# A change to a kernel

A Trainium2 kernel in Tile. Each change is traced through the code before it is run; then its result is given, and at the end why.

## The inputs

From the reference program:

~~~python
D_MODEL = 1024
BATCH = 1
SEQ = 256
DEPTH = 1
HEAD_DIM = 64
SWA_Q_HEADS = 8
SWA_KV_HEADS = 2
SWA_GROUP = SWA_Q_HEADS // SWA_KV_HEADS
WINDOW = 128
FOX_HEADS = 4
MLA_HEADS = 4
MLA_Q_RANK = 256
MLA_KV_RANK = 128
MLA_NOPE_DIM = 64
MLA_ROPE_DIM = 32
MLA_V_DIM = 64
ROPE_THETA = 10000.0
REL_BUCKETS = 32
REL_MAX_DIST = 128
D_FF = 2816
CONV_WIDTH = 3
Q_BLOCK = 128
EPS = 1e-6
NEG_INF = -1e30
SWA_WIDTH = SWA_Q_HEADS * HEAD_DIM
FOX_WIDTH = FOX_HEADS * HEAD_DIM
MLA_WIDTH = MLA_HEADS * MLA_V_DIM
MIX_WIDTH = SWA_WIDTH + FOX_WIDTH + MLA_WIDTH
SWA_COLS = (SWA_Q_HEADS + 2 * SWA_KV_HEADS) * HEAD_DIM
FOX_COLS = 3 * FOX_HEADS * HEAD_DIM + FOX_HEADS
MLA_COLS = MLA_Q_RANK + MLA_KV_RANK + MLA_ROPE_DIM
IN_COLS = SWA_COLS + FOX_COLS + MLA_COLS
MLA_QK_DIM = MLA_NOPE_DIM + MLA_ROPE_DIM
GLA_HEADS = 4
GLA_DK = 64
GLA_DV = 128
GLA_KEY_W = GLA_HEADS * GLA_DK
GLA_VAL_W = GLA_HEADS * GLA_DV
GLA_GATE_RANK = 16
GLA_GATE_NORMALIZER = 16.0
GLA_CHUNK = 64
def setup_inputs(seed=0):
    out = dict(first_inputs(seed))
    for name, value in second_inputs(seed + 1).items():
        if name != "x":
            out[name + "_2"] = value
    return out
def setup_inputs(seed=0):
    import zlib
    import numpy as np
    out = dict(_drawn_inputs(seed))
    spreads = {}
    factors = {'swa_sinks': 3.383,
     'b_alpha_2': 4.084,
     'gla_norm_g_2': 3.243,
     'pool_scale_2': 3.422,
     'b_router_group_2': 17.685,
     'b_router_expert_2': 27.131,
     'norm2_g_2': 2.881}
    for name, (base, spread) in spreads.items():
        noise = np.random.default_rng([zlib.crc32(name.encode()), seed]).standard_normal(out[name].shape)
        drawn = base * np.exp(spread * noise) if base else spread * noise
        out[name] = __import__('jax').numpy.asarray(drawn.astype(out[name].dtype))
    for name, factor in factors.items():
        out[name] = (out[name] * factor).astype(out[name].dtype)
    return out
~~~

## The kernel

This version passes the check below. Parts that the changes do not touch are left out, as marked.

~~~python
from contextlib import ExitStack
import numpy as np
import concourse.bass as bass
import concourse.tile as tile
from concourse import mybir
from concourse._compat import with_exitstack
F32 = mybir.dt.float32
F32R = mybir.dt.float32r
BF16 = mybir.dt.bfloat16
I32 = mybir.dt.int32
ACTF = mybir.ActivationFunctionType
ALU = mybir.AluOpType
AX = mybir.AxisListType
# ... lines 14 to 16 left out
NA = 4
NC_ = 6
def constants():
# ... lines 20 to 34 left out
    oh = np.zeros((32, 384), f)
# ... lines 36 to 65 left out
        for tt in range(256):
# ... lines 67 to 75 left out
class Slot:
    def __init__(self, pool):
        self.pool, self.kept = pool, None
    def take(self, keep=False):
        t = self.kept or self.pool.tile([128, 2048], F32, name="raw", tag="raw")
        if keep:
            self.kept = t
        return t
@with_exitstack
def emit(ctx, tc, I, C, out, dump=None, stop=None):
    nc = tc.nc
    act, dve, pool, pe, sp = nc.scalar, nc.vector, nc.gpsimd, nc.tensor, nc.sync
    dump = dump or (lambda *a: None)
    const = ctx.enter_context(tc.tile_pool(name="const", bufs=1))
    xp = ctx.enter_context(tc.tile_pool(name="xp", bufs=1))
    gb = ctx.enter_context(tc.tile_pool(name="gb", bufs=2))
    sm = ctx.enter_context(tc.tile_pool(name="sm", bufs=4))
    ring = ctx.enter_context(tc.tile_pool(name="ring", bufs=NA))
# ... lines 94 to 97 left out
    yp = dense.enter_context(tc.tile_pool(name="yp", bufs=1))
# ... lines 99 to 107 left out
    def mm(o, l, r, start, stop_, **kw):
        last_mm[0] = pe.matmul(o, lhsT=l, rhs=r, start=start, stop=stop_, **kw)
    def dma(o, i, eng=None):
        (eng or sp).dma_start(out=o, in_=i)
# ... lines 112 to 127 left out
    def tk(t):
        return slice(t * 128, (t + 1) * 128)
    plan, rings = [], []
    ready = {}
    free = [Slot(ring) for _ in range(NA)]
    def open_ring(st, n, **kw):
        i = len(rings)
        rings.append(i)
        p = st.enter_context(tc.tile_pool(name=f"ring{i}", bufs=n, **kw))
        free.extend(Slot(p) for _ in range(n))
        pump(n)
    def add_load(key, parts, second=(), keep=False):
        plan.append((key, parts, second, keep))
    def pump(n=1):
        rest = []
        for _ in range(n):
            if not plan:
                break
            key, parts, second, keep = plan.pop(0)
            slot = free.pop(0)
            ready[key] = slot.take(keep), slot
            fill(key, parts)
            rest.append((key, second))
            while plan and plan[0][0] in ready:
                fill(*plan.pop(0)[:2])
        for r_ in rest:
            fill(*r_)
    def fill(key, parts):
        for f_, src in parts:
# ... lines 157 to 161 left out
    def drop(*keys):
        for k in keys:
            free.append(ready.pop(k)[1])
        pump(len(keys))
    turns, own, srcs = [0], [0], [spl, spl, spl, lent]
    def split(views, p=None):
        if p is None:
            p = srcs[turns[0] % len(srcs)]
            turns[0] += 1
        if p is lent:
            w = p.tile([128, 2048], F32R, name="wHL", tag="raw")
            H, L = w[:, 0:1024], w[:, 1024:2048]
        elif callable(p):
            H, L = p()
        else:
            i = own[0] % 3 if p is spl else ""
            own[0] += p is spl
            H, L = [p.tile([128, 1024], F32R, name="w" + q, tag=f"w{q}{i}") for q in "HL"]
        for f_, raw in views:
            hv, lv = f_(H), f_(L)
            act.activation(out=hv, in_=raw, func=ACTF.Copy)
            dve.tensor_tensor(out=lv, in0=raw, in1=hv.bitcast(F32), op=ALU.subtract)
        return H, L
    def split_view(raw, a, b, p=None):
        return split([(lambda t: v3(t, a, b), raw)], p)
    def split_act(o, src, **kw):
        act.activation(out=o[0], in_=src, func=ACTF.Copy)
        last_low[0] = dve.tensor_tensor(out=o[1], in0=src, in1=o[0].bitcast(F32), op=ALU.subtract)
    def proj_b(ps, HL, hT, a, b, c0=0, m=128):
        Hv, Lv = (t if len(t.shape) == 3 else v3(t, a, b) for t in HL)
        hH, hL = hT
        for k in range(a):
            for i, (w, h) in enumerate(((Hv, hH), (Hv, hL), (Lv, hH))):
                mm(ps, w[:, k, c0:c0 + m], h[:, k, :], k == 0 and i == 0, k == a - 1 and i == 2)
    def proj_a(ps, wv, hk, first, last):
        (wH, wL), (aH, aL) = wv, hk
        for i, (a_, w) in enumerate(((aH, wH), (aL, wH), (aH, wL))):
            mm(ps, a_, w, first and i == 0, last and i == 2)
    def feed(units, side=None, per=1, ahead=3):
        q = []
        n = 0
        for i in range(len(units)):
            while n < len(units) and n <= i + (ahead(i) if callable(ahead) else ahead):
                q.append(units[n][0]())
                n += 1
            units[i][1](q.pop(0))
            step(side, per)
    def step(side, n=1):
        if side is not None:
            for _ in range(n):
                if next(side, None) is None:
                    return
    def drain(side):
        for _ in side:
            pass
    def rr(*gens):
        gens = list(gens)
        while gens:
            for g_ in list(gens):
                if next(g_, None) is None:
# ... lines 222 to 229 left out
    def unit_b(key, view, a, b, hT, evac, last=False, c0=0, m=128):
        def prep():
            HL = split_view(view(take(key)), a, b)
            if last:
# ... lines 234 to 240 left out
    def units_a(key, n, hT, evac, hold=False):
# ... lines 242 to 249 left out
        def mk(i, u):
# ... lines 251 to 255 left out
            def run(HL):
                if not bs:
                    bs.extend(acc2())
                one(0, i, u, HL)
                held.append((i, u, HL))
# ... lines 261 to 266 left out
    def units_rows(keys, aT, ys, tail, spare={}, mid=None, order=()):
        n = 2 * len(keys)
        held = []
        def one(c, t, HL, hfs, last):
            for hf in hfs:
                s_ = slice(hf * 512, (hf + 1) * 512)
                proj_a(ys[t][hf], (HL[0][:, s_], HL[1][:, s_]), aT(c, t), c == 0, last)
        def mk(c):
# ... lines 275 to 280 left out
            def run(HL):
                one(c, 0, HL, (0, 1), c == n - 1)
                held.append((c, HL))
                if mid and c == n - 1:
                    mid()
                if c < n - tail or c == n - 1:
                    HLs = dict(held)
                    for o_ in c == n - 1 and order or [(c_, (0, 1), c_ == n - 1) for c_, _ in held]:
                        if callable(o_):
                            o_()
                        else:
                            one(o_[0], 1, HLs[o_[0]], o_[1], o_[2])
# ... lines 293 to 295 left out
    last_pow, last_sq, last_v = [None], [None], [None]
    def rstd(ss, n, scale=1.0):
        v = sm.tile([128, 8], F32, name="rsv", tag="rsv")
        r = sm.tile([128, 8], F32, name="rsr", tag="rsr")
        last_v[0] = dve.tensor_scalar(out=v[:, :n], in0=ss, scalar1=scale, scalar2=1e-6,
                                      op0=ALU.mult, op1=ALU.add)
        pool.tensor_tensor(out=r[:, :n], in0=v[:, :n], in1=mhalf[:, :n], op=ALU.pow)
        return r
    def diag_rows(o, r, n):
        dve.tensor_tensor(out=o, in0=ident[:, None, :].to_broadcast([128, n, 128]),
                          in1=r[:, 0:n, None].to_broadcast([128, n, 128]), op=ALU.mult)
    def rstd_halves(h0, h1, dve_half, by_sqrt=False):
        s = sm.tile([128, 2], F32, name="ssq", tag="ssq")
        j = yp.tile([128, 512], BF16, name="junk", tag="junk")
        act.activation(out=j, in_=h0, func=ACTF.Square, scale=1.0 / 32, accum_out=s[:, 0:1])
        if dve_half:
            dve.tensor_tensor_reduce(out=yp.tile([128, 1024], F32, name="yg", tag="yg")[:, 0:512], in0=h1, in1=h1,
                                     op0=ALU.mult, op1=ALU.add, scale=1.0 / 1024, scalar=0.0, accum_out=s[:, 1:2])
        else:
            last_sq[0] = act.activation(out=j, in_=h1, func=ACTF.Square, scale=1.0 / 32, accum_out=s[:, 1:2])
        v = sm.tile([128, 8], F32, name="rsv", tag="rsv")
        r = sm.tile([128, 8], F32, name="rsr", tag="rsr")
        last_v[0] = last_pow[0] = dve.tensor_scalar(out=v[:, 0:1], in0=s[:, 0:1], scalar1=s[:, 1:2], scalar2=1e-6,
                                                    op0=ALU.add, op1=ALU.add)
        if by_sqrt:
            act.activation(out=r[:, 1:2], in_=v[:, 0:1], func=ACTF.Sqrt)
# ... lines 322 to 324 left out
            dve.tensor_scalar(out=r[:, 4:5], in0=r[:, 3:4], scalar1=-0.5, scalar2=1.5, op0=ALU.mult, op1=ALU.add)
# ... lines 326 to 329 left out
    def gain_rows(ap, eng=None):
        g = gb.tile([128, 1024], F32, name="gain", tag="gain")
        dma(g, bcast_rows(ap, 1024), eng or pool)
        return [g[:, 0:512], g[:, 512:1024]]
    def norm_to_hT(t, g, hT):
        r = rstd_halves(x[:, t, 0:512], x[:, t, 512:1024], False)
        for q in range(2):
# ... lines 337 to 340 left out
            for i in range(4):
                pe.transpose(b[:, tk(i)], xs[:, tk(i)], ident)
            split_act([h[:, 4 * q:4 * q + 4, tk(t)] for h in hT], v3(b, 4, 128))
    def first_norm(t):
        h0, h1 = x[:, t, 0:512], x[:, t, 512:1024]
        r = rstd_halves(h0, h1, t == 0, True)
        for q in range(2):
# ... lines 348 to 350 left out
            for i in range(4):
                last_mm[0] = pe.transpose(b[:, tk(i)], xs[:, tk(i)], ident)
            for i in range(4):
                k = 4 * q + i
                act.mul(hT[0][:, k, tk(t)], b[:, tk(i)], g_col[:, k:k + 1])
                dve.scalar_tensor_tensor(out=hT[1][:, k, tk(t)], in0=b[:, tk(i)], scalar=g_col[:, k:k + 1],
                                         in1=hT[0][:, k, tk(t)].bitcast(F32), op0=ALU.mult, op1=ALU.subtract)
    def post(y, t, g):
        r = rstd_halves(y[0], y[1], False)
        with tc.issue_after(last_v[0].ins):
# ... lines 361 to 363 left out
        for q in range(2):
            s_ = slice(q * 512, (q + 1) * 512)
            dve.scalar_tensor_tensor(out=x[:, t, s_], in0=y[q], scalar=r[:, 0:1], in1=x[:, t, s_],
                                     op0=ALU.mult, op1=ALU.add)
        yield 1
    def slot_hT():
        return [hp2.tile([128, 8, 256], F32R, name="h" + q, tag="raw") for q in "HL"]
    def new_hT(p):
        return [p.tile([128, 8, 256], F32R, name="h" + q, tag="h" + q, bufs=1) for q in "HL"]
    def cload(name, shape, dt=F32, eng=None, p=const):
# ... lines 374 to 380 stand in the diff
    dma(g_col, I["attn_pre_norm"].rearrange("o (k p) -> p (o k)", p=128), act)
    ident = cload("ident", [128, 128], eng=act)
    table("sqrt_and_others")
    mhalf = const.tile([128, 8], F32, name="mhalf")
    dve.memset(mhalf, -0.5)
    two = sm.tile([128, 8], F32, name="rsr", tag="rsr")
# ... lines 387 to 428 left out
    def branch_loads(j):
        cs = slice(256 * j, 256 * j + 256)
# ... lines 431 to 439 left out
    pieces = [(slice(512 * h + a, 512 * h + b), h, slice(a, b))
              for h, a, b in ((0, 0, 512), (1, 0, 256), (1, 256, 512))]
    def expert_loads(b):
        whole = b != 2
        for nm in ("w_exp_gate_2", "w_exp_up_2"):
            for e in range(4 * b, 4 * b + 4):
                src = I[nm][0, e].rearrange("(p k) f -> p k f", k=8)
                halves = [[(lambda t, k=k: v3(t, 8, 256)[:, k, :], src[:, k, :])]
                          for k in (slice(0, 4), slice(4, 8))]
                if whole:
                    add_load((nm, e), [(lambda t: v3(t, 8, 256), src)], keep=True)
                else:
                    add_load((nm, e), *halves, keep=True)
        for s_ in [p_[0] for p_ in pieces] if b == 7 else [slice(0, 1024)]:
            for e in range(4 * b, 4 * b + 4):
                src = I["w_exp_down_2"][0, e].rearrange("(p c) n -> p c n", c=2)
                rows = [slice(0, 1), slice(1, 2)] if b == 1 else [slice(0, 2)]
                add_load(("ed", e), *[[(lambda t, c=c, s_=s_: v3(t, 2, 1024)[:, c, s_], src[:, c, s_])] for c in rows],
                         keep=True)
    for b_ in range(8):
        expert_loads(b_)
    pump(NA)
# ... lines 462 to 470 left out
    ap_ctx = ctx.enter_context(ExitStack())
    ab = ap_ctx.enter_context(tc.tile_pool(name="ab", bufs=1))
    sx = ap_ctx.enter_context(tc.tile_pool(name="sx", bufs=2))
# ... lines 474 to 487 left out
    def bias_rows():
        b = bank()
        mm(b[0:8, 0:384], relb, oh_rel, True, True)
        dve.tensor_tensor(out=neg_rel, in0=b[0:8, 0:384], in1=neg_rel, op=ALU.add)
# ... lines 492 to 522 left out
    def k_evac(ps):
        for g in range(2):
            for r in range(2):
                (act.copy if r else dve.tensor_copy)(kT[64 * r:64 * r + 64, g, :], ps[64 * g:64 * g + 64, :])
    def cols_unit(key, i, c, evac):
        return unit_b((key, i), lambda r: v3(r, 8, 256)[:, :, tk(c)], 8, 128, hT, evac, c == 1)
    def vf_evac(t, ps):
        dve.tensor_tensor(out=fz[:, t, :], in0=ps[:, 384:388], in1=fbB, op=ALU.add)
        act.copy(vf[:, t, :], ps[:, 0:384])
    units = (units_a("vf", 388, hT, vf_evac, True)
             + [unit_b(("sk", 0), lambda r: v3(r, 8, 128), 8, 128, hT, k_evac, True)]
             + [cols_unit("sq", c // 2, c % 2, lambda ps, c=c: act.mul(qT[:, c, :], ps, 0.125)) for c in range(4)])
    feed(units[:6] + [then(bias_rows)] + units[6:])
    b = bank()
    pe.transpose(b[:, 0:vr], vt[0:vr, :], ident[0:vr, 0:vr])
    for i in range(2):
        pe.transpose(b[:, 32 + 88 * i:120 + 88 * i], cv[:, i, :], ident[0:88, 0:88])
# ... lines 540 to 547 left out
    def exps(S, nk, nm, l):
        for i in range(4):
            act.activation(out=S[:, i, :nk], in_=S[:, i, :nk], func=ACTF.Exp,
                           bias=nm[:, i:i + 1], accum_out=l[:, i:i + 1])
            if i % 2:
                yield 1
    def transpose_p(P, kt, eng):
        b = bank()
        for i in range(4):
            pe.transpose(b[:, tk(i)], P[:, i, tk(kt)], ident)
        pt = sx.tile([128, 512], F32, name="pt", tag="pt", bufs=5)
        (act.copy if eng else dve.tensor_copy)(pt, b)
        return pt
    def finish(n, ob, c0, nh, l):
# ... lines 562 to 565 left out
        dve.tensor_tensor(out=v3(o, nh, 64), in0=v3(ob, nh, 64),
                          in1=r_[:, 0:nh, None].to_broadcast([128, nh, 64]), op=ALU.mult)
        st = sx.tile([128, 1], F32, name="st1", tag="st1", bufs=4)
        j = yp.tile([128, 512], BF16, name="junk", tag="junk")
        act.activation(out=j[:, 0:w], in_=o[:, 0:w], func=ACTF.Square, accum_out=st, scale=float(w ** -0.5))
        yield 1
        rs = rstd(st, 1)
        g_ = g_mix[c0 // 4][:, 128 * (c0 % 4):128 * (c0 % 4) + w]
        dve.scalar_tensor_tensor(out=o[:, 0:w], in0=o[:, 0:w], scalar=rs[:, 0:1], in1=g_, op0=ALU.mult, op1=ALU.mult)
        b = bank()
        for i in range(nh // 2):
            pe.transpose(b[:, tk(i)], o[:, tk(i)], ident)
        split_act([h[:, c0:c0 + nh // 2, tk(n)] for h in mT], v3(b, nh // 2, 128))
        yield 1
    def swa(n):
        nk = 128 * (n + 1)
        per = 512 // nk
        m, l, nm, es = small("m8"), small("l8"), small("nm8"), small("es8")
        Ss = [s_tile(), s_tile()]
        for c0 in range(0, 4, per):
            for par in range(2):
# ... lines 587 to 589 left out
                for i in range(per):
                    c = c0 + i
                    mm(bv[:, i, :], qT[r0:r0 + 64, c, tk(n)], kT[r0:r0 + 64, c // 2, 0:nk], True, True)
# ... lines 593 to 691 left out
    def latents(t, c_):
# ... lines 693 to 695 left out
        act.activation(out=j[:, 256:384], in_=c_[:, 256:384], func=ACTF.Square, accum_out=st[:, 1:2],
                       scale=float(128 ** -0.5))
        rs = rstd(st, 2)
# ... lines 699 to 756 left out
    side = rr(swa_all, gate_steps, mla)
# ... lines 758 to 761 left out
    side = rr(swa_all, fox, mla)
    while swa_all.gi_frame and next(side, None):
        pass
    side = rr(mla, fox)
    if stop == "attn":
        drain(side)
# ... lines 768 to 786 left out
    drain(side)
    ap_ctx.close()
    h_ctx.close()
    open_ring(ctx, 2, side="right")
# ... lines 791 to 803 left out
    def conv(i, j, ps):
# ... lines 805 to 808 left out
        act.activation(out=u[:, i, :], in_=ps, func=ACTF.Identity,
                       scale=convp[:, 2, jj:jj + 1], bias=convp[:, 3, jj:jj + 1])
# ... lines 811 to 833 left out
        HL = split_view(v3(take(("gv", c // 2)), 4, 512)[:, 2 * (c % 2):2 * (c % 2) + 2, :], 2, 512, gvp)
# ... lines 835 to 865 left out
        for jj, i, kh, HL in pieces1:
# ... lines 867 to 967 left out
    def qk_unit(key, d2, sc, c):
        return unit_b((key, 0), lambda r: v3(r, 8, 256)[:, :, tk(c)], 8, 128, hT,
                      lambda ps: act.mul(d2[:, c, :], ps, sc), c == 1)
    def r_evac(h, ps):
        sg_ = bm1.tile([128, 2, 256], F32, name="mg", tag="mg", bufs=1)[:, 0]
        act.activation(out=sg_, in_=ps, func=ACTF.Sigmoid)
# ... lines 974 to 976 left out
    def gla():
        b = bank()
        for t in range(2):
            mm(b[:, t * 256:(t + 1) * 256], aT[:, tk(t)], wal, True, True)
# ... lines 981 to 983 left out
        act.activation(out=lt, in_=zv, func=ACTF.Abs)
        act.activation(out=lt, in_=lt, func=ACTF.Exp, scale=-1.0)
        act.activation(out=lt, in_=lt, func=ACTF.Ln, bias=1.0)
        yield 1
        dve.scalar_tensor_tensor(out=la, in0=zv, scalar=0.0, in1=lt, op0=ALU.min, op1=ALU.subtract)
# ... lines 989 to 991 left out
        for c in range(2):
            for t in range(2):
                mm(bv[:, c, tk(t)], la[:, t, tk(c)], tri2, True, True)
# ... lines 995 to 997 left out
        for c in range(2):
            for n in range(4):
                act.activation(out=ke[:, c, n * 64:(n + 1) * 64], in_=bv[:, c, n * 64:(n + 1) * 64],
                               func=ACTF.Exp, scale=-1.0, bias=bl[:, c, n:n + 1])
        yield 1
        eb = bt("eb", [128, 2, 256])
        act.activation(out=eb, in_=bv, func=ACTF.Exp)
        dve.tensor_tensor(out=ke, in0=ke, in1=kT2, op=ALU.mult)
        enb = bt("enb", [128, 2, 256], tag="t2b")
        act.activation(out=enb, in_=bv, func=ACTF.Exp, scale=-1.0)
        yield 1
        b = bank()
        for t in range(2):
            for c in range(2):
                o = (t * 2 + c) * 128
                pe.transpose(b[:, o:o + 128], ke[:, c, tk(t)], ident)
        kend = bt("kend", [128, 2, 256], tag="t2a")
        act.copy(kend, v3(b, 2, 256))
# ... lines 1016 to 1020 left out
        for n in range(3):
            t, r0 = n // 2, 64 * (n % 2)
            b = bank()
            for h in range(4):
                mm(b[64 * (h % 2):64 * (h % 2) + 64, tk(h // 2)],
                   kend[r0:r0 + 64, t, h * 64:(h + 1) * 64], v2[r0:r0 + 64, t, tk(h)],
                   True, True, skip_group_check=True)
# ... lines 1028 to 1030 left out
            else:
                for c in range(2):
                    dve.scalar_tensor_tensor(out=S[:, c, :], in0=st_[n][:, c, :],
                                             scalar=eb[:, c, 64 * n + 63:64 * n + 64],
                                             in1=b[:, tk(c)], op0=ALU.mult, op1=ALU.add)
            st_.append(S)
# ... lines 1037 to 1039 left out
        for par in range(2):
# ... lines 1041 to 1043 left out
            for t in range(2):
                for c in range(2):
                    mm(b4[:, t, c, :], kd[r0:r0 + 64, c, tk(t)], qd[r0:r0 + 64, c, tk(t)], True, True)
            sc = bt("sc", [128, 4, 128], tag=("t2a", "t2b")[par])
            last_pow[0] = pool.memset(sc, 0.0)
            dve.copy_predicated(out=sc, mask=gmask[:, None, :].to_broadcast([128, 4, 128]), data=v3(b, 4, 128))
            scs.append(sc)
            yield 1
        sq2 = bt("sq2", [128, 2, 2, 256], tag="t4")
        for par in range(2):
            r0 = 64 * par
            ob = bank()
            for c in range(2):
                h = 2 * c + par
                for t in range(2):
                    mm(ob[:, c * 256 + t * 128:c * 256 + t * 128 + 128], v2[:, t, tk(h)],
                       scs[par][:, 2 * t + c, :], True, False)
                    ns = [n for n in (2 * t, 2 * t + 1) if n > 0]
                    for n in ns:
                        mm(ob[:, c * 256 + n * 64:c * 256 + n * 64 + 64], st_[n][r0:r0 + 64, c, :],
                           qd[r0:r0 + 64, c, n * 64:(n + 1) * 64], False, n == ns[-1])
            dve.tensor_copy(out=oT2[:, par], in_=v3(ob, 2, 256))
            act.activation(out=sq2[:, par], in_=v3(ob, 2, 256), func=ACTF.Square)
            yield 1
        b = bank()
        for i in range(8):
            mm(b[:, i:i + 1], sq2[:, i // 4, i // 2 % 2, tk(i % 2)], ones[:, 0:1], True, True)
# ... lines 1071 to 1073 left out
        for par in range(2):
            b = bank()
            mm(b, ones, dg[:, 4 * par:4 * par + 4, :].rearrange("p i s -> p (i s)"), True, True)
            dve.tensor_tensor(out=oT2[:, par], in0=oT2[:, par], in1=v3(b, 2, 256), op=ALU.mult)
        yield 1
        for c in range(2):
            for h in (2 * c, 2 * c + 1):
                dve.tensor_tensor(out=rT[:, h, :], in0=oT2[:, h % 2, h // 2, :], in1=rT[:, h, :], op=ALU.mult)
            split_act([o_[:, 2 * c:2 * c + 2, :] for o_ in og], rT[:, 2 * c:2 * c + 2, :])
            yield 1
    pm = [bm1.tile([128, 4, 256], F32R, name="pm" + q) for q in "HL"]
    def pooling():
        pl = bt("pl", [128, 4, 256])
        for q in range(2):
            b = bank()
            for i in range(2):
                g = 2 * q + i
                o = i * 256
                mm(b[:, o:o + 128], up[:, 0, tk(g)], band0[:, g, 0:128], True, True)
                mm(b[:, o + 128:o + 256], up[:, 1, tk(g)], band1[:, g, :], True, False)
                mm(b[:, o + 128:o + 144], up[:, 0, tk(g)], band0[:, g, 128:144], False, True)
            dve.tensor_copy(out=pl[:, 2 * q:2 * q + 2, :], in_=v3(b, 2, 256))
            yield 1
        for q in range(2):
            b = bank()
            for i in range(2):
                g = 2 * q + i
                mm(b[:, i * 256:(i + 1) * 256], pw[:, g, :], pl[:, g, :], True, True)
            for i in range(2):
                g = 2 * q + i
                ps = b[:, i * 256:(i + 1) * 256]
                act.mul(pm[0][:, g, :], ps, vec("pool_scale_2", g))
                dve.scalar_tensor_tensor(out=pm[1][:, g, :], in0=ps, scalar=vec("pool_scale_2", g),
                                         in1=pm[0][:, g, :].bitcast(F32), op0=ALU.mult, op1=ALU.subtract)
# ... lines 1108 to 1112 left out
    def gate_unit(i, m):
        def evac(ps):
            act.activation(out=(mix[m] if i else mix_tile(m))[:, i], in_=ps, func=ACTF.Sigmoid)
        return unit_b((("gg", "gp")[i], m // 2), lambda r: v3(r, 8, 256)[:, :, tk(m % 2)], 8, 128, hT,
                      evac, m % 2 == 1)
    def branch_unit(m):
# ... lines 1119 to 1123 left out
        def run(HL):
# ... lines 1125 to 1130 left out
            dve.tensor_tensor(out=mg[:, 0], in0=mg[:, 0], in1=mg[:, 1], op=ALU.add)
# ... lines 1132 to 1135 left out
    def router_loads():
        mp_ = ctx.enter_context(tc.tile_pool(name="mo", bufs=1, side="right", reuse_waits="tile"))
        tmp = gb.tile([128, 1024], F32, name="rt", tag="gain")
        used = [0]
        def T(name, shape, dt=F32):
            mo[name] = mp_.tile(shape, dt, name=name)
            return mo[name]
# ... lines 1143 to 1145 left out
            used[0] += n
            if len(shape) > 2:
                e = "abcd"[:len(shape) - 1]
                v = v.rearrange("p (%s) -> p %s" % (" ".join(e), " ".join(e)), **dict(zip(e, shape[1:])))
            mo[name] = v
            return v
# ... lines 1152 to 1158 stand in the diff
        for n, shape in (("lg", [128, 2, 36]), ("mx", [128, 2, 2]), ("e4", [128, 2, 4]), ("em", [128, 2, 32]),
                         ("ke", [128, 2, 32]), ("m8", [128, 2, 8]), ("k8", [128, 2, 8]), ("ex", [128, 2, 4]),
                         ("sc", [128, 2, 4]), ("cf", [1, 1])):
            G(n, shape)
        mo["A"] = G("A", [128, 32]).bitcast(BF16).rearrange("p (a b) -> p a b", a=2)
        wrt = G("wrt", [128, 8, 36])
        gk, brt, rev = G("gk", [128, 8]), G("brt", [128, 36]), G("rev", [128, 8])
        g2, iota, gf8 = T("g2", [128, 8]), T("iota", [128, 32]), T("gf8", [8, 128])
# ... lines 1167 to 1179 left out
        pool.tensor_tensor(out=wrt, in0=wrt, in1=gk[:, :, None].to_broadcast([128, 8, 36]), op=ALU.mult)
    work = []
    def steps(n):
        for _ in range(n):
            for g_ in list(work):
                if next(g_, None) is None:
# ... lines 1186 to 1188 left out
    def finish_gla():
# ... lines 1190 to 1194 left out
        open_ring(ctx, 6, side="right", reuse_waits="tile")
        dump("og", og[0].bitcast(F32))
    r_units, p_units = [r_unit(h) for h in range(4)], units_a("pu", 512, hT, lambda t, b: (act.copy if t else dve.tensor_copy)(up[:, t, :], b))
    gates = [gate_unit(i, m) for m in range(8) for i in range(2)]
    units = with_steps([alpha_unit()], 0) + [then(lambda: work.append(gla()))]
    units += with_steps([qk_unit("gk", kT2, 1.0, 0), qk_unit("gk", kT2, 1.0, 1), qk_unit("gq", qT2, 0.125, 0),
                         qk_unit("gq", qT2, 0.125, 1)], 1)
    units += with_steps(r_units, 1) + with_steps(p_units, 1)
    units += [then(lambda: work.append(pooling()))] + with_steps(gates[:8], 1) + [then(finish_gla)] + gates[8:]
# ... lines 1204 to 1212 stand in the diff
    def stt(o, a, sc, b, op0, op1):
        return dve.scalar_tensor_tensor(out=o, in0=a, scalar=sc, in1=b, op0=op0, op1=op1)
    def top(o, n):
        dve.tensor_reduce(out=o, in_=n, axis=AX.X, op=ALU.max)
    bc = [128, 4, 8]
    lgb, xTs = {}, {}
    def turn(t, hf):
        s_ = slice(hf * 512, (hf + 1) * 512)
        tt(x[:, t, s_], x[:, t, s_], y2[t][hf], ALU.add)
        b = bank()
        for i in range(4):
            last_mm[0] = pe.transpose(b[:, tk(i)], x[:, t, 512 * hf + 128 * i:512 * hf + 128 * i + 128], ident)
        xTs[t, hf] = yp.tile([128, 512], F32, name="xs", tag="xs", bufs=2)
        (act.copy if hf else dve.tensor_copy)(xTs[t, hf], b)
    def logits(t, hf):
        if hf == 0:
            lgb[t] = bank()
        for i in range(4):
            k = 4 * hf + i
            mm(lgb[t][:, 0:36], xTs[t, hf][:, tk(i)], mo["wrt"][:, k, :], k == 0, k == 7)
# ... lines 1233 to 1239 stand in the diff
        gm, gf = R["mx"][:, t, 0:1], R["mx"][:, t, 1:2]
        top(gm, G)
        stt(e4, G, gm, R["rev"][:, 4:8], ALU.is_ge, ALU.mult)
        top(gf, e4)
        dve.tensor_scalar(out=e4, in0=e4, scalar1=gf, scalar2=-3e38, op0=ALU.is_lt, op1=ALU.mult)
        tt(v3(em, 4, 8), e4[:, :, None].to_broadcast(bc), L, ALU.add)
        dve.max(out=m8, in_=em)
        stt(v3(ke, 4, 8), v3(em, 4, 8), m8[:, 1:2], R["rev"][:, None, :].to_broadcast(bc), ALU.is_ge, ALU.mult)
        stt(ke, em, m8[:, 1:2], ke, ALU.is_gt, ALU.add)
        dve.max(out=k8, in_=ke)
        dve.tensor_scalar(out=R["A"][:, t], in0=ke, scalar1=k8[:, 1:2], scalar2=None, op0=ALU.is_ge)
    wu_ = units_rows([("wo2", i) for i in range(4)],
                     lambda c, t: (mix[c][:, 0, tk(t)], mix[c][:, 1, tk(t)]), y2, 4,
                     {5: lambda: (gb.tile([128, 1024], F32R, name="wH", tag="gain"),
                                  yp.tile([128, 1024], F32R, name="wL", tag="yg"))},
                     order=[(4, (0,), False), (4, (1,), False), (6, (0,), False), lambda: (turn(0, 0), turn(0, 1)), (5, (0,), False), (7, (0,), True), (6, (1,), False), lambda: (logits(0, 0), logits(0, 1), scale_logits(0), choose(0)), lambda: turn(1, 0), (5, (1,), False), (7, (1,), True), lambda: logits(1, 0)])
    feed(units + [then(switch)] + wu_)
# ... lines 1257 to 1264 stand in the diff
        if t:
            mm(b[:, 0:32], onesb, A[:, 0, :], True, False)
        mm(b[:, 0:32], strib, A[:, t, :], t == 0, True)
        stt(rk2[:, t], A[:, t], -1000.0, b[:, 0:32], ALU.mult, ALU.add)
        if t:
            for t_ in range(2):
                mm(b[0:1, 64:96], onesb[:, 0:1], A[:, t_, :], t_ == 0, t_ == 1)
            rb.append(b)
    def count(b):
        cf = R["cf"]
        top(cf, b[0:1, 64:96])
        dve.tensor_scalar(out=cf, in0=cf, scalar1=31.0, scalar2=1.0 / 32, op0=ALU.add, op1=ALU.mult)
        dve.tensor_scalar(out=cf, in0=cf, scalar1=-0.499, scalar2=None, op0=ALU.add)
        dve.tensor_copy(out=cnt_i, in_=cf)
    def weights():
        mx, ex, sc = R["mx"], R["ex"], R["sc"]
        tt(ex, R["lg"][:, :, 0:4], mx[:, :, 0:1].to_broadcast([128, 2, 4]), ALU.subtract)
        tt(sc[:, :, 0:1], R["m8"][:, :, 1:2], R["m8"][:, :, 0:1], ALU.subtract)
        act.activation(out=ex, in_=ex, func=ACTF.Exp)
        act.activation(out=sc[:, :, 0:1], in_=sc[:, :, 0:1], func=ACTF.Exp)
        table("silu_and_others")
        dve.tensor_reduce(out=sc[:, :, 1:2], in_=ex, axis=AX.X, op=ALU.add)
        stt(sc[:, :, 2:3], sc[:, :, 0:1], 1.0, sc[:, :, 1:2], ALU.add, ALU.mult)
        dve.reciprocal(sc[:, :, 2:3], sc[:, :, 2:3])
        tt(sc[:, :, 3:4], sc[:, :, 2:3], sc[:, :, 0:1], ALU.mult)
        for t in range(2):
            ke, k8 = R["ke"][:, t], R["k8"][:, t]
            for o, i in ((Wt[:, t], 0), (R["em"][:, t], 1)):
                dve.tensor_scalar(out=o, in0=ke, scalar1=k8[:, i:i + 1], scalar2=sc[:, t, 2 + i:3 + i],
                                  op0=ALU.is_equal, op1=ALU.mult)
            tt(Wt[:, t], Wt[:, t], R["em"][:, t], ALU.add)
    def one_hots(o, t, b_):
# ... lines 1297 to 1333 stand in the diff
        for q in range(2):
            b = bank()
            for k in range(4):
                c_ = 4 * q + k
                mm(b[:, tk(k)], ident[0:8, c_:c_ + 1].to_broadcast([8, 128]), gf8, True, True)
            act.copy(g[:, q * 512:(q + 1) * 512], b)
        return slots, g, v3(z, 2, 1024), sm.tile([128, 2, 4], F32, name="s4", tag="s4")
    def final_piece(st, ys, i):
# ... lines 1342 to 1382 stand in the diff
                for k in range(8):
                    for c in range(4):
                        if k == 0 and c and b_ == 7 and i:
                            keep_warm(8)
                        mm(gu[32 * c:32 * c + 32, i * 256:(i + 1) * 256], xg[:, k, 32 * c:32 * c + 32],
# ... lines 1388 to 1399 stand in the diff
            for c in range(2):
# ... lines 1401 to 1415 stand in the diff
                    final_piece(st, ys, i)
            for i, (s_, hf, o_) in enumerate(pieces):
                db = bank()[:, o_]
                for cc in range(2):
                    for c in range(4):
                        mm(db[32 * c:32 * c + 32, :], aT_[:, cc, 32 * c:32 * c + 32], raws[c][:, cc, s_],
# ... lines 1422 to 1431 stand in the diff
            drop(*[("ed", 4 * b_ + c) for c in range(4)])
        return st
    turn(1, 1)
    keep_warm(3)
    logits(1, 1)
# ... lines 1437 to 1442 left out
        choose(1)
        rank(1)
        keep_warm(0)
    def after_gather():
        with tc.issue_after(last_v[0].ins):
# ... lines 1448 to 1455 stand in the diff
    dump("Wt", Wt)
    nwin = nc.values_load(cnt_i[0:1, 0:1], min_val=1, max_val=8)
    final(st)
    with tc.For_i(1, nwin, 1):
        dve.tensor_scalar(out=rk2, in0=rk2, scalar1=-32.0, scalar2=None, op0=ALU.add)
        for b_ in range(8):
            expert_loads(b_)
        slot = free.pop(0)
        prev = v3(slot.take(), 4, 512)
        for i in range(4):
            dve.tensor_copy(out=prev[:, i], in_=ys[i // 2][i % 2])
        pump(len(free))
        st = experts(et, ys, prev=prev)
# ... lines 1469 to 1493 left out
~~~

## The check

Each version is built for the chip and then run in the instruction-level simulator with its race detector on. The run must end, and the outputs must be finite and agree with the reference within bounds. A version can fail by a data race, a semaphore race, a deadlock, NaN or inf, wrong values, a read of memory that it has not written, or a refusal by the build. The simulator fills memory that was never written with NaN and refuses most reads of bytes that still belong to an earlier tile. Tile gives a tile its slot at its first write; tiles of one tag take their slots in the order in which the code first writes them, while other ready work may be reordered; a deadlock over slots is found when the kernel is built.

## Change 1, to the kernel above

~~~diff
--- before.py
+++ after.py
@@ -374,7 +374,7 @@
         t = p.tile(shape, dt, name="c_" + name)
         dma(t, C[name], eng or pool)
         return t
-    x = xp.tile([128, 2, 1024], F32, name="x")
+    x = xp.tile([128, 2, 1024], F32, name="x", tag="raw")
     dma(x[:, 0, :], I["x"][0, tk(0), :])
     dma(x[:, 1, :], I["x"][0, tk(1), :])
     g_col = const.tile([128, 8], F32, name="g_col")
@@ -1152,7 +1152,7 @@
         def GB(name):
             mo[name] = G(name, [128, 64]).bitcast(BF16)
             return mo[name]
-        T("rs", [128, 2])
+        T("rs", [128, 2, 2], F32R)
         T("rk2", [128, 2, 32])
         T("Wt", [128, 2, 32])
         T("cnt_i", [1, 1], I32)
@@ -1204,9 +1204,15 @@
     units.append(then(lambda: (free.extend([Slot(hp2), Slot(hp2)]), pump(2))))
     units += [branch_unit(m) for m in range(8)]
     y2 = [acc2(), acc2()]
+    xHL = []
     def switch():
         h_ctx.close()
-        open_ring(ctx, 2, side="right", reuse_waits="tile")
+        xh = ctx.enter_context(tc.tile_pool(name="xh", bufs=1, side="right", reuse_waits="tile"))
+        xHL.extend(xh.tile([128, 2, 1024], F32R, name="x" + q) for q in "HL")
+    def split_x(t):
+        xH, xL = xHL
+        act.activation(out=xH[:, t], in_=x[:, t], func=ACTF.Copy)
+        pool.tensor_tensor(out=xL[:, t], in0=x[:, t], in1=xH[:, t].bitcast(F32), op=ALU.subtract)
     R = mo
     def tt(o, a, c_, op):
         dve.tensor_tensor(out=o, in0=a, in1=c_, op=op)
@@ -1233,7 +1239,10 @@
     def scale_logits(t):
         r = rstd_halves(x[:, t, 0:512], x[:, t, 512:1024], False)
         stt(R["lg"][:, t], lgb[t][:, 0:36], r[:, 0:1], mo["brt"], ALU.mult, ALU.add)
-        act.copy(R["rs"][:, t:t + 1], r[:, 0:1])
+        rs_ = R["rs"][:, t]
+        act.activation(out=rs_[:, 0:1], in_=r[:, 0:1], func=ACTF.Copy)
+        tt(rs_[:, 1:2], r[:, 0:1], rs_[:, 0:1].bitcast(F32), ALU.subtract)
+        split_x(t)
     def choose(t):
         G, L = R["lg"][:, t, 0:4], R["lg"][:, t, 4:36].rearrange("p (g e) -> p g e", g=4)
         e4, em, ke, m8, k8 = (R[n][:, t] for n in ("e4", "em", "ke", "m8", "k8"))
@@ -1257,8 +1266,8 @@
     rs, rk2, Wt, cnt_i = mo["rs"], mo["rk2"], mo["Wt"], mo["cnt_i"]
     rev, iota, strib, onesb, g2, gf8 = (mo[n] for n in ("rev", "iota", "strib", "onesb", "g2", "gf8"))
     A = mo["A"]
-    def xk(t, k):
-        return x[:, t, :].rearrange("p (d k) -> p k d", k=8)[:, k, :]
+    def xk(i, t, k):
+        return xHL[i][:, t, :].rearrange("p (d k) -> p k d", k=8)[:, k, :]
     rb = []
     def rank(t):
         b = bank()
@@ -1297,37 +1306,38 @@
         tt(o[:, t], rk2[:, t, 4 * b_:4 * b_ + 4, None].to_broadcast([128, 4, 32]),
            iota[:, None, :].to_broadcast([128, 4, 32]), ALU.is_equal)
     def gather(et, b_, half=None):
-        oh = et.tile([128, 2, 4, 32], F32, name="oh", tag="oh", bufs=1)
+        oh = et.tile([128, 2, 4, 32], F32R, name="oh", tag="oh", bufs=1)
         bq = acc2()
         for t in range(2):
             if t and half:
                 half()
             one_hots(oh, t, b_)
-            last_v[0] = dve.tensor_scalar(out=oh[:, t], in0=oh[:, t], scalar1=rs[:, t:t + 1], scalar2=None,
-                                          op0=ALU.mult)
             for q in range(2):
                 for i in range(4):
-                    mm(bq[q][:, tk(i)], xk(t, 4 * q + i), oh[:, t].rearrange("p e r -> p (e r)"),
-                       t == 0 and i == 0, t == 1, skip_group_check=True)
+                    for j in range(2):
+                        mm(bq[q][:, tk(i)], xk(j, t, 4 * q + i), oh[:, t].rearrange("p e r -> p (e r)"),
+                           t == 0 and i == 0 and j == 0, t == 1 and j == 1, skip_group_check=True)
         xg = gb.tile([128, 8, 128], F32, name="xg", tag="gain")
         for q in range(2):
             tt(xg[:, 4 * q:4 * q + 4, :], v3(bq[q], 4, 128),
                g2[:, 4 * q:4 * q + 4, None].to_broadcast([128, 4, 128]), ALU.mult)
-        return xg
-    def back(et, b_):
+        return xg, oh
+    def back(et, b_, oh):
         sw = et.tile([128, 2, 4, 32], F32, name="sw", tag="a", bufs=1)
         for t in range(2):
-            one_hots(sw, t, b_)
             wv = Wt[:, t, 4 * b_:4 * b_ + 4]
-            tt(sw[:, t], sw[:, t], wv[:, :, None].to_broadcast([128, 4, 32]), ALU.mult)
+            tt(sw[:, t], oh[:, t].bitcast(F32), wv[:, :, None].to_broadcast([128, 4, 32]), ALU.mult)
         b = bank()
         for t in range(2):
             pe.transpose(b[:, tk(t)], sw[:, t].rearrange("p e r -> p (e r)"), ident)
-        ohT = et.tile([128, 256], F32, name="ohT", tag="ohT", bufs=1)
-        wsl = et.tile([128, 1], F32, name="wsl", tag="wsl")
+        for t in range(2):
+            mm(b[:, 256:258], oh[:, t].rearrange("p e r -> p (e r)"), rs[:, t], t == 0, t == 1, skip_group_check=True)
+        ohT = et.tile([128, 256], F32R, name="ohT", tag="ohT", bufs=1)
+        wsl = et.tile([128, 2], F32, name="wsl", tag="wsl")
+        dve.tensor_reduce(out=wsl[:, 1:2], in_=b[:, 256:258], axis=AX.X, op=ALU.add)
         dve.tensor_scalar(out=ohT, in0=b[:, 0:256], scalar1=0.0, scalar2=None, op0=ALU.is_gt)
-        dve.tensor_reduce(out=wsl, in_=b[:, 0:256], axis=AX.X, op=ALU.add)
-        return ohT, wsl
+        dve.tensor_reduce(out=wsl[:, 0:1], in_=b[:, 0:256], axis=AX.X, op=ALU.add)
+        return ohT, wsl[:, 0:1], wsl[:, 1:2]
     def final_start():
         slots = free.pop(0), free.pop(0)
         g, z = (s_.take() for s_ in slots)
@@ -1342,41 +1352,43 @@
         _, g, z, s4 = st
         s_, hf, o_ = pieces[i]
         for t in range(2):
-            zp = z[:, t, s_]
-            tt(zp, x[:, t, s_], ys[t][hf][:, o_], ALU.add)
-            if t == 1 and i == 2:
-                dve.tensor_tensor_reduce(out=g[:, 1024:1024 + o_.stop - o_.start], in0=zp, in1=zp,
-                                         op0=ALU.mult, op1=ALU.add, scale=1.0 / 1024, scalar=0.0,
-                                         accum_out=s4[:, t, i:i + 1])
+            src = ys[t][hf][:, o_]
+            if i == 2 and t == 1:
+                zp = z[:, t, s_]
+                dve.tensor_copy(out=zp, in_=src)
+                dve.tensor_tensor_reduce(out=g[:, 1024:1024 + o_.stop - o_.start], in0=zp, in1=zp, op0=ALU.mult,
+                                         op1=ALU.add, scale=1.0 / 1024, scalar=0.0, accum_out=s4[:, t, i:i + 1])
             else:
-                act.activation(out=g[:, 1536:1536 + o_.stop - o_.start], in_=zp,
+                act.activation(out=g[:, 1536:1536 + o_.stop - o_.start], in_=src,
                                func=ACTF.Square, scale=1.0 / 32, accum_out=s4[:, t, i:i + 1])
-            if i == 0:
-                pool.tensor_tensor(out=zp, in0=zp, in1=g[:, s_], op=ALU.mult)
+            if i < 2:
+                tt(z[:, t, s_], src, g[:, s_], ALU.mult)
     def final(st):
         slots, g, z, s4 = st
         s2 = sm.tile([128, 2], F32, name="ssq", tag="ssq")
         dve.tensor_reduce(out=s2, in_=s4[:, :, 0:3], axis=AX.X, op=ALU.add)
         r = rstd(s2, 2)
-        h = slice(512, 1024)
+        s_, hf, o_ = pieces[2]
         with tc.issue_after(last_v[0].ins):
-            tt(z[:, 0, h], z[:, 0, h], g[:, h], ALU.mult)
+            for t in range(2):
+                tt(z[:, t, s_], z[:, t, s_] if t else ys[t][hf][:, o_], g[:, s_], ALU.mult)
         for q, t in ((0, 0), (0, 1), (1, 0), (1, 1)):
             zq = z[:, t, q * 512:(q + 1) * 512]
-            if (q, t) == (1, 1):
-                stt(zq, zq, r[:, 1:2], g[:, h], ALU.mult, ALU.mult)
-            elif t:
+            if (q, t) == (0, 1):
                 act.mul(zq, zq, r[:, t:t + 1])
             else:
                 dve.tensor_scalar(out=zq, in0=zq, scalar1=r[:, t:t + 1], scalar2=None, op0=ALU.mult)
-            dma(out[0, tk(t), q * 512:(q + 1) * 512], zq)
+            dma(out[0, tk(t), q * 512:(q + 1) * 512], zq, act if (q, t) == (0, 1) else sp)
         free.extend(slots)
     def experts(et, ys, hook=None, prev=None, half=None):
         nxt = gather(et, 0, half)
         if hook:
             hook()
+        if prev is None:
+            identr = gb.tile([128, 128], F32R, name="identr", tag="gain")
+            dve.tensor_copy(out=identr, in_=ident)
         for b_ in range(8):
-            xg = nxt
+            xg, oh = nxt
             gu = bank()
             for i, nm in enumerate(("w_exp_gate_2", "w_exp_up_2")):
                 raws = [v3(take((nm, 4 * b_ + c)), 8, 256) for c in range(4)]
@@ -1388,12 +1400,18 @@
                            raws[c][:, k, :], k == 0, k == 7, skip_group_check=True)
                 drop(*[(nm, 4 * b_ + c) for c in range(4)])
                 if i == 0:
-                    ohT, wsl = back(et, b_)
+                    ohT, wsl, rsl = back(et, b_, oh)
+                    if b_ == 0 and prev is None:
+                        for t in range(2):
+                            for hf in range(2):
+                                for xp_ in xHL:
+                                    mm(ys[t][hf], identr, xp_[:, t, hf * 512:(hf + 1) * 512], xp_ is xHL[0], False,
+                                       skip_group_check=True)
                     if b_ == 7:
                         st = final_start()
             a = et.tile([128, 256], F32, name="a", tag="a", bufs=1)
-            act.activation(out=a, in_=gu[:, 0:256], func=ACTF.Silu)
-            tt(a, a, gu[:, 256:512], ALU.mult)
+            act.activation(out=a, in_=gu[:, 0:256], func=ACTF.Silu, scale=rsl)
+            stt(a, gu[:, 256:512], rsl, a, ALU.mult, ALU.mult)
             if b_ < 7:
                 nxt = gather(et, b_ + 1)
             b = bank()
@@ -1401,15 +1419,16 @@
                 last_mm[0] = pe.transpose(b[:, tk(c)], a.rearrange("p (f c) -> p c f", c=2)[:, c, :], ident)
             if b_ == 7:
                 keep_warm(4)
-            aT_ = et.tile([128, 2, 128], F32, name="aT_", tag="aT_", bufs=1)
+            aT_ = et.tile([128, 2, 128], F32, name="aT_", tag="a", bufs=1)
             dve.tensor_copy(out=aT_, in_=v3(b, 2, 128))
             raws = [v3(take(("ed", 4 * b_ + c)), 2, 1024) for c in range(4)]
-            y = gb.tile([128, 1024], F32, name="y", tag="gain")
+            yp_ = []
             def sums(i):
                 s_, hf, o_ = pieces[i]
                 for t in range(2):
-                    mm(ys[t][hf][:, o_], ohT[:, tk(t)], y[:, s_], b_ == 0 and o_.start == 0,
-                       b_ == 7, skip_group_check=True)
+                    for j in range(2):
+                        mm(ys[t][hf][:, o_], ohT[:, tk(t)], yp_[i][:, j, 0:o_.stop - o_.start],
+                           b_ == 0 and o_.start == 0 and prev is not None and j == 0, b_ == 7 and j == 1, skip_group_check=True)
                     if b_ == 7 and prev is not None:
                         tt(ys[t][hf][:, o_], ys[t][hf][:, o_], prev[:, 2 * t + hf, o_], ALU.add)
                 if b_ == 7:
@@ -1422,10 +1441,12 @@
                            cc == 0, cc == 1, skip_group_check=True)
                 if i:
                     sums(i - 1)
-                if i == 1:
-                    dve.tensor_scalar(out=y[:, s_], in0=db, scalar1=wsl, scalar2=None, op0=ALU.mult)
-                else:
-                    act.mul(y[:, s_], db, wsl)
+                n = o_.stop - o_.start
+                y = et.tile([128, 2, 256], F32R, name="y", tag="y", bufs=1) if i else \
+                    gb.tile([128, 2, 512], F32R, name="y", tag="gain")
+                yp_.append(y)
+                act.mul(y[:, 0, 0:n], db, wsl)
+                stt(y[:, 1, 0:n], db, wsl, y[:, 0, 0:n].bitcast(F32), ALU.mult, ALU.subtract)
                 if b_ == 7 and i < 2:
                     keep_warm(2)
             sums(2)
@@ -1448,8 +1469,9 @@
             weights()
             count(rb[0])
     last = [ctx.enter_context(tc.tile_pool(name=f"last{i}", bufs=1, reuse_waits="tile")) for i in range(6)]
-    free.extend(Slot(last[i]) for i in (0, 1, 2, 3, 4, 5))
-    pump(len(last))
+    free.extend(Slot(last[i]) for i in range(6))
+    free.append(Slot(xp))
+    pump(len(last) + 1)
     et = ctx.enter_context(tc.tile_pool(name="et", bufs=2, reuse_waits="tile"))
     ys = [acc2(), acc2()]
     st = experts(et, ys, after_gather, half=second_half)
~~~

### Trace

1. Hunks in order.
- `x` gets tag "raw" in `xp` (bufs=1, 8 KiB per partition).
- `rs` becomes F32R [128,2,2].
- `switch` opens `xh` with xH and xL (8 KiB each) where a two-slot ring stood; `split_x` fills them.
- `scale_logits` writes `rs` as high and low parts, then calls `split_x(t)`.
- `xk` reads xHL.
- `gather` uses an F32R `oh`, unscaled, with two matmuls per column group, and returns `oh`.
- `back` reuses `oh` and adds a matmul into `b[:, 256:258]`; `wsl` has two columns; `ohT` is F32R.
- `final_piece` and `final` read `ys` without x.
- `experts` adds `identr` (tag "gain"), seeds `ys` from xHL and scales by `rsl`; `aT_` moves to tag "a"; `y` is split in two.
- `free` gains `Slot(xp)`; `pump(7)`.

2. Space. The ring of `open_ring(ctx, 2, ...)` was 2 x 8 KiB, and xH plus xL are 16 KiB on the same side. In `et`, `aT_` leaves its own tag (minus 1 KiB) and `y` [128,2,256] F32R arrives with bufs=1 (plus 2 KiB). `wsl` and `rs` grow by a few bytes. Net growth is about 1 KiB, and the total cannot be formed from the printed lines.

3. Does the load into `Slot(xp)` overwrite x while x is still wanted? `pump(len(last) + 1)` is emitted before `experts`, and `second_half` runs inside `gather(et, 0, half)`. The line calling `scale_logits(1)` is left out. If it lies in `second_half`, x[:,1] is read after the new raw tile is requested. The new tile gets the slot only at its first write, and x is given back only after all of its accessors, the later ones included. The load therefore waits for `split_x(1)`.

4. Could that wait close a cycle? `scale_logits(1)` needs `x`, `lgb[1]`, `r` and `mo["brt"]`; `split_x(1)` needs xHL. None of these come from an expert load. The wo2 loads belong to earlier slots. The first write of the second "raw" tile in `xp` comes in code order after the first, so the tag order agrees. No cycle appears.

5. Slot count. `pump(7)` takes seven keys for six `last` slots and one `xp` slot. Counting 4 + 2 + 1 + 6 + 2 + 7 gives 22 slots, against 23 before. A block holds 4 gate, 4 up and 4 down keys, 12. At b_=7 the gate `drop` precedes `final_start`, which pops two; the last 8 keys fit easily, so the plan is empty and four slots are free. In the `For_i` body one slot goes to `prev`, leaving 21. No pop meets an empty list.

6. Who writes xHL before the first read? `switch` runs before `wu_`, whose order includes `scale_logits(0)`, so `split_x(0)` writes plane 0 of both tiles. Plane 1 comes from `scale_logits(1)`, whose caller is unseen; `choose(1)` needs its `lg` in the passing code, so the call precedes `choose(1)`. `half()` runs before the t=1 gather. The GpSimd subtraction has only SBUF operands, which that engine may access. Both names are distinct ("xH", "xL"), the form that `pm` uses for two live tiles.

7. PSUM flags in `gather`. In bank bq[q], t=0, i=0, j=0 starts and clears the bank's bits. For i=0, j=1 the bits are set, so it adds. For i=1, j=0 its columns are clear, so it overwrites, and j=1 adds. At t=1 all add, through j=1. The Trainium skill's PSUM page gives this rule: clear over the bank, then overwrite or add per column. The sum is (xH+xL) selected by a 0/1 matrix, as intended.

8. `back`: transposes fill columns 0..255, then the t=0 matmul starts at 256:258. Does clearing the bits lose the transposes? The same page says that bits are cleared, not data. The t=1 matmul adds. The reduction over the two columns gives rsH+rsL of the slot's token. An empty slot gets zero, so Silu(0)=0 and `a` is 0, finite.

9. Seeding `ys`. At b_=0 with prev None, each of four banks takes `identr` times xH with start, over 512 columns, then xL without. `sums` then has start False throughout, because `prev is not None` is False, so b_=0 adds onto x. In `For_i`, hf=0 starts at piece 0 and hf=1 at piece 1; piece 2 finds clear bits in columns 256..511 and overwrites at j=0, then adds at j=1. `prev`, copied from `ys`, already holds x, and adding it restores the running sum once. x is counted exactly once.

10. Tag "gain", bufs=2. First writes run: rt, wH, xg0, identr, xg1, y0, xg2. `identr` needs the slot of `rt`, whose views `weights` and `count` read; `hook()` emits those before the copy. xg1 follows the last up matmuls of block 0, and y0 follows the four seeds that read `identr`. Middle trip: xg4's reads end before `gather(et, 5)`; y3 ends at `sums(0)` of block 3, before xg5. Acyclic.

11. Tags in `et`. "a": sw, a, aT_, then the next sw; transposes of sw precede Silu, transposes of `a` precede the aT_ copy, and ed matmuls precede the next `back`. "oh": its last reads, the multiply and the two matmuls in `back(b_)`, come before `gather(et, b_ + 1)`. "y": piece 1 is read by `sums(1)`, emitted before piece 2 is written; `sums(2)` precedes the next block. `wsl` has two buffers and one live block. All close.

12. Removed scaling: the line setting `last_v[0]` in `gather` is gone. `after_gather` then hangs on the DVE instruction left by `rstd_halves`, which is set and earlier in the program. The edge only orders the same queue. Values: gate times rs enters through `scale=rsl`, and up times rs through `stt(a, ..., rsl, a, ...)`, equal to scaling the token first. Both scalars are fp32 [128,1].

13. Final. Pieces 0 and 1 write z as ys times g for both t; piece 2 stays in `ys` for t=0 and is copied for t=1, and `final` multiplies both by g. Columns 0..1023 are covered once. Scratch at g[:,1536:2048] and g[:,1024:1280] is outside the gain's 1024 columns. Each sum of squares goes to s4 columns 0..2, reduced once. The new DVE instructions read at most one tensor from PSUM. Scalar and Vector reads of one `ys` bank are a same-bank pair within a tensor, which Tile serializes.

14. Both sides of each new F32R matmul are F32R tiles: xHL with oh, oh with rs, identr with xHL, ohT with y. Halves keep the precision that one rounded operand would lose.

15. The riskiest new access is the load into x's own slot while x[:,1] may still be read; the release after all accessors of x closes it (step 3). The remaining doubts are the unformed space total and the F32R output on GpSimd, for which the Trainium skill does not say anything against. Forecast: the version is expected to pass.

Verdict before the run: it passes the check (chance of passing: 77 in 100).

### Result

The version passed the check. It also gave the right result on a Trainium2 chip.

## Why change 1 passed

A near version was refused by the build:

~~~text
ValueError: Not enough space for pool "et" with 8.5625 kb per partition, max_allocated=0 in MemoryType.SB. There was 5.5625 kb per partition left
  Pool allocated at kernel.py:1476
  line 1514, in kernel: emit(tc, ins, cst, out)
~~~

From that version to this one (the hunks that bear on the fault; 3 others are left out):

~~~diff
--- before.py
+++ after.py
@@ -1205,14 +1205,13 @@
     units += [branch_unit(m) for m in range(8)]
     y2 = [acc2(), acc2()]
-    xHs = []
+    xHL = []
     def switch():
         h_ctx.close()
         xh = ctx.enter_context(tc.tile_pool(name="xh", bufs=1, side="right", reuse_waits="tile"))
-        xHs.append(xh.tile([128, 2, 1024], F32R, name="xH"))
-        open_ring(ctx, 1, side="right", reuse_waits="tile")
+        xHL.extend(xh.tile([128, 2, 1024], F32R, name="x" + q) for q in "HL")
     def split_x(t):
-        xH = xHs[0]
+        xH, xL = xHL
         act.activation(out=xH[:, t], in_=x[:, t], func=ACTF.Copy)
-        pool.tensor_tensor(out=x[:, t].bitcast(F32R), in0=x[:, t], in1=xH[:, t].bitcast(F32), op=ALU.subtract)
+        pool.tensor_tensor(out=xL[:, t], in0=x[:, t], in1=xH[:, t].bitcast(F32), op=ALU.subtract)
     R = mo
     def tt(o, a, c_, op):
@@ -1388,5 +1386,5 @@
             hook()
         if prev is None:
-            identr = et.tile([128, 128], F32R, name="identr", bufs=1)
+            identr = gb.tile([128, 128], F32R, name="identr", tag="gain")
             dve.tensor_copy(out=identr, in_=ident)
         for b_ in range(8):
@@ -1422,5 +1420,5 @@
             if b_ == 7:
                 keep_warm(4)
-            aT_ = et.tile([128, 2, 128], F32, name="aT_", tag="aT_", bufs=1)
+            aT_ = et.tile([128, 2, 128], F32, name="aT_", tag="a", bufs=1)
             dve.tensor_copy(out=aT_, in_=v3(b, 2, 128))
             raws = [v3(take(("ed", 4 * b_ + c)), 2, 1024) for c in range(4)]
@@ -1445,5 +1443,5 @@
                     sums(i - 1)
                 n = o_.stop - o_.start
-                y = et.tile([128, 2, 256], F32R, name="y", tag="y", bufs=2) if i else \
+                y = et.tile([128, 2, 256], F32R, name="y", tag="y", bufs=1) if i else \
                     gb.tile([128, 2, 512], F32R, name="y", tag="gain")
                 yp_.append(y)
~~~

The tightest place is the space of pool `et`. The message gives the rule: the pool must fit in what is left, and the near version asked for 8.5625 kb with 5.5625 kb left.

Recounted from the shapes, this version's `et` holds `oh` 1, tag "a" 1, `ohT` 1, `wsl` 0.0625 (two buffers padded to 32 bytes) and `y` 2, together 5.0625 KiB. The near version also held a separate `aT_` of 1, a second `y` buffer of 2 and `identr` of 0.5, which gives exactly 8.5625. The three lines that differ are `tag="a"` on `aT_`, `bufs=1` on `y`, and `tag="gain"` on `identr`.

On the other side, xL takes the 8 KiB that the near version gave to `open_ring(ctx, 1, ...)`. The room left is therefore likely the same 5.5625, with 0.5 KiB to spare.

The sharing is sound by code order. The transposes of `a` precede the copy into `aT_`. `sums(i - 1)` is emitted before the next `y` is written, so one buffer does for pieces 1 and 2. `identr` is last read by the seeds of block 0, before `y` of that block is written.

The trace in hindsight. The forecast was right. Steps 10 and 11 decided it: they closed the slot sharing that makes `et` fit. Step 2 counted about 1 KiB of growth correctly (4.0625 to 5.0625 KiB) but left the total open; the message and this pass settle it. Its "`wsl` and `rs` grow by a few bytes" is false as to space: each stays within one 32-byte pad.

Step 5 is false in "four slots are free": of its 22 slots, 8 hold the up and down keys after the gate `drop` at b_=7, so 14 are free. Its conclusion stands.

Steps 3, 4, 6 and 12 rested partly on the left-out caller of `scale_logits(1)`; step 5 also on hp2's left-out lifetime. The pass settles step 15's doubts about space and the F32R output on GpSimd for this version, and the chip run gave the right result.

To carry over. When a change adds buffers to a nearly full pool and shares tags or cuts `bufs` to pay for them, add the pool up with padding, and check that each earlier tile's last read is emitted before the first write of the tile that takes its slot, or does not depend on that write, directly or through other work.
